# A change to a kernel

A Trainium2 kernel in raw Bass. Each change is traced through the code before it is run; then its result is given, and at the end why.

## The inputs

From the reference program:

~~~python
D_MODEL = 1024
BATCH = 1
SEQ = 512
DEPTH = 2
CHUNK = 64
MIX_WIDTH = D_MODEL
ATT_HEADS = 8
ATT_HEAD_DIM = 64
ATT_WIDTH = ATT_HEADS * ATT_HEAD_DIM
LEFT_CHUNKS = 8
BAND = (LEFT_CHUNKS + 1) * CHUNK
REL_CLIP = 256
RET_HEADS = 4
RET_HEAD_DIM = 128
RET_WIDTH = RET_HEADS * RET_HEAD_DIM
SPLIT_WIDTHS = (ATT_WIDTH, ATT_WIDTH, ATT_WIDTH, ATT_WIDTH,
                RET_WIDTH, RET_WIDTH, RET_WIDTH, RET_WIDTH)
IN_WIDTH = sum(SPLIT_WIDTHS)
EPS = 1e-6
ROPE_BASE = 10000.0
NEG_INF = -1e30
N_A = DEPTH // 2
N_B = DEPTH - N_A
N_HEADS = 16
HEAD_DIM = D_MODEL // N_HEADS
D_FF = 2816
CONV_WIDTH = 31
Q_BLOCK = 128
RMS_EPS = 1e-6
LN_EPS = 1e-5
HALF_STEP = 0.5
_drawn_inputs = setup_inputs
def setup_inputs(seed=0):
    out = dict(first_inputs(seed))
    for name, value in second_inputs(seed + 1).items():
        if name != "x":
            out[name + "_2"] = value
    return out
def setup_inputs(seed=0):
    import zlib
    import numpy as np
    out = dict(_drawn_inputs(seed))
    spreads = {}
    factors = {'rel_bias': 6.923,
     'ffn1_norm_2': 4.979,
     'mix_norm_2': 4.387,
     'ffn2_norm_2': 5.97,
     'conv_b_pw1_2': 26.036,
     'conv_b_dw_2': 20.044,
     'conv_ln_g_2': 16.39,
     'conv_ln_b_2': 32.674,
     'conv_b_pw2_2': 22.935,
     'kv_norm_2': 17.345,
     'final_norm_2': 8.742}
    for name, (base, spread) in spreads.items():
        noise = np.random.default_rng([zlib.crc32(name.encode()), seed]).standard_normal(out[name].shape)
        drawn = base * np.exp(spread * noise) if base else spread * noise
        out[name] = __import__('jax').numpy.asarray(drawn.astype(out[name].dtype))
    for name, factor in factors.items():
        out[name] = (out[name] * factor).astype(out[name].dtype)
    return out
~~~

## The kernel

This version passes the check below. Parts that the changes do not touch are left out, as marked.

~~~python
import math
import numpy as np
import concourse.bass as bass
from concourse import mybir
P = 128
DEPTH = 2
D_MODEL = 1024
SEQ = 512
KD = D_MODEL // P
ST = SEQ // P
ATT_HEADS, ATT_DIM = 8, 64
ATT_PAIRS = ATT_HEADS // 2
BAND_CHUNK = 64
REL_CLIP = 256
RET_HEADS, RET_DIM = 4, 128
SB_HEADS, SB_DIM = 16, 64
SB_PAIRS = SB_HEADS // 2
D_FF = 2816
KF = D_FF // P
# ... lines 20 to 26 stand in the diff
MASK = 2.0 ** 100
ROPE_BASE = 10000.0
CHUNK = 16 * P
DOWN_CHUNK = KF_HALF * P
VECS = [
    ("norm0", KD), ("norm1", KD), ("final_gain", KD),
    ("ffn1_norm0", KD), ("ffn1_norm1", KD), ("mix_norm0", KD), ("mix_norm1", KD),
# ... lines 34 to 39 stand in the diff
    VCOL[_name] = N_VECS
    N_VECS += _n
class Tally:
    def __init__(self, sem):
        self.sem, self.count, self.offset = sem, 0, 0
    def inc(self, instruction, by=1):
        instruction.then_inc(self.sem, by)
        self.count += by
    def now(self):
        return self.count + self.offset
class Loop:
    def __init__(self, eng, start, end, per):
        self.eng, self.start, self.end, self.per = eng, start, end, per
    def __enter__(self):
        self.before = {t: t.count for t in self.per}
        self.fori = self.eng.Fori(self.start, self.end)
        i = self.fori.__enter__()
        for t, m in self.per.items():
            t.offset = (i - self.start) * m
        return i
    def __exit__(self, *error):
        if error[0] is None:
            for t, m in self.per.items():
                assert t.count - self.before[t] == m, (t.count - self.before[t], m)
                t.count, t.offset = self.before[t] + (self.end - self.start) * m, 0
        return self.fori.__exit__(*error)
ROUND = 16
# ... lines 67 to 81 left out
def plan():
# ... lines 83 to 90 left out
    first, uses, c, u = {}, {}, 0, 0
    for name, chunks, used in order:
        first[name], uses[name] = c, u
# ... lines 94 to 96 left out
def build(nc, x_t, positions, vecs_d, bias_d, decay_d, w_feat, w_tok, w_out, w_up, w_down, w_pw1, w_pw2,
# ... lines 98 to 100 left out
    order, first, uses = plan()
    def sb(name, shape, dt=f32):
        return nc.alloc_sbuf_tensor(name, shape, dt)
    raw = sb("raw", [P, 2, CHUNK])
    w_hi = sb("w_hi", [P, 2, CHUNK], f32r)
    w_lo = sb("w_lo", [P, 2, CHUNK], f32r)
# ... lines 107 to 109 left out
    vecs = sb("vecs", [P, N_VECS])
    tmp = sb("tmp", [P, 6, SEQ])
    sq_sum = sb("sq_sum", [P, SEQ])
    rms_b = sb("rms_b", [P, SEQ])
    ident = sb("ident", [P, P])
    ones = sb("ones", [P, P])
# ... lines 116 to 120 left out
    small = sb("small", [P, 64])
    rms_t = small[:, 0:4]
    root_t = small[:, 4:8]
    eps_rms = small[:, 8:9]
    eps_ln = small[:, 9:10]
    neg_max = small[:, 48:52]
    row_sum = small[:, 52:56]
# ... lines 128 to 134 stand in the diff
    base = nc.sbuf_base
    words = 2 * KF * SEQ
    def region(name, word, shape, dt=f32):
        assert word + math.prod(shape[1:]) <= words, name
        return nc.alloc_sbuf_tensor_at(name, shape, dt, offset=base + 4 * word)
    hid_hi = region("hid_hi", 0, [P, KF, SEQ], f32r)
    hid_lo = region("hid_lo", KF * SEQ, [P, KF, SEQ], f32r)
    qk = region("qk", 0, [P, 8, SEQ])
    v_tok = region("v_tok", 4096, [P, ST, SEQ])
    gates = region("gates", 6144, [P, 8, SEQ])
    bias = region("bias", 10240, [P, ATT_HEADS, SEQ])
    decay = region("decay", 10240, [P, RET_HEADS, SEQ])
    rope = region("rope", 14336, [P, 2, SEQ])
    q_st = region("q_st", 15360, [P, 2, SEQ])
    k_st = region("k_st", 16384, [P, 2, SEQ])
    v_st = region("v_st", 17408, [P, 2, ST, P])
    score = region("score", 18432, [P, 4, SEQ])
    pos_raw = region("pos_raw", 20480, [P, SEQ], i32)
    rope_rms = region("rope_rms", 18432, [P, 2, SEQ])
# ... lines 154 to 162 stand in the diff
    sb_q_st = region("sb_q_st", 12288, [P, 2, SEQ])
    sb_k_st = region("sb_k_st", 13312, [P, 2, SEQ])
    sb_v_st = region("sb_v_st", 14336, [P, 2, ST, P])
    Z_BANK = [0, 1, 2, 3, 6, 0, 1, 2, 3, 7, 0, 1, 2, 3, 6, 7]
    SPAN = [P * (r + 1) for r in range(ST)]
    SPAN_AT = [sum(SPAN[:r]) for r in range(ST)]
    soft_hi = region("soft_hi", 15360, [P, 2, sum(SPAN)], f32r)
    soft_lo = region("soft_lo", 17920, [P, 2, sum(SPAN)], f32r)
    stick = region("stick", 20480, [P, 4, SEQ])
    ps = nc.alloc_psum_tensor("ps", [P, 8, SEQ], f32)
    k_spill = nc.dram_tensor("k_spill", [P, KD, SEQ], f32).ap()
    v_spill = nc.dram_tensor("v_spill", [P, ST, D_MODEL], f32).ap()
    def semaphore(name):
        return nc.alloc_semaphore(name)
    raw_full = [semaphore("raw_full0"), semaphore("raw_full1")]
    hi_ready = semaphore("hi_ready")
    lo_ready = semaphore("lo_ready")
    chunk_done = semaphore("chunk_done")
    banks_free = [semaphore("banks_free0"), semaphore("banks_free1")]
# ... lines 182 to 215 left out
    ret_scores = semaphore("ret_scores")
    ret_values = semaphore("ret_values")
    ret_squares = semaphore("ret_squares")
    ret_sums = semaphore("ret_sums")
    ret_roots = semaphore("ret_roots")
    ret_invs = semaphore("ret_invs")
    ret_rows = semaphore("ret_rows")
# ... lines 223 to 236 stand in the diff
    ln_hi = semaphore("ln_hi")
    spilled = semaphore("spilled")
    refilled = semaphore("refilled")
    sb_z = semaphore("sb_z")
    sb_abs = semaphore("sb_abs")
    sb_log = semaphore("sb_log")
    sb_soft = semaphore("sb_soft")
    sb_arg = semaphore("sb_arg")
    sb_exp = semaphore("sb_exp")
    sb_values = semaphore("sb_values")
    stored = semaphore("stored")
    dve_link = semaphore("dve_link")
    act_link = semaphore("act_link")
    pool_link = semaphore("pool_link")
# ... lines 251 to 266 left out
    def col(name, j=0):
        return vecs[:, bass.ds(VCOL[name] + j, 1)]
# ... lines 269 to 275 left out
    def _(sp):
        def stream(name, source, start=0, end=None):
            c0, w = first[name], width(name)
            def pair(i):
                for s in range(2):
                    if c0 or not isinstance(i, int) or i:
                        sp.wait_ge(lo_ready, c0 + 2 * i + s - 1)
                    sp.dma_start(raw[:, s, 0:w], source[2 * i + s, :, :]).then_inc(raw_full[s], 16)
            pairs = phase_chunks[name] // 2 if end is None else end
            if c0 and pairs - start > 1:
                with sp.Fori(start, pairs) as i:
                    pair(i)
            else:
                for i in range(start, pairs):
                    pair(i)
        sp.dma_start(vecs[:, :], vecs_d).then_inc(vecs_loaded, 16)
        sp.dma_start(raw[:, 0, :], w_feat[0, 0, :, :]).then_inc(raw_full[0], 16)
        for half in range(2):
            for k in range(KD // 2 * half, KD // 2 * (half + 1)):
                sp.dma_start(x[:, k, :], x_t[k, :, :]).then_inc(x_loaded[half], 16)
        sp.dma_start(raw[:, 1, :], w_feat[0, 1, :, :]).then_inc(raw_full[1], 16)
        for l in range(DEPTH):
            if l == 0:
                stream("att_in0", w_feat[0, 0:6], 1)
                sp.dma_start(pos_raw[:, :], positions.partition_broadcast(P)).then_inc(pos_loaded, 16)
            else:
                sp.wait_ge(y_split, 8)
            sp.dma_start(bias[:, :, :], bias_d[l].rearrange("h p n -> p h n")).then_inc(bias_loaded, 16)
            if l:
                stream(f"att_in{l}", w_feat[l, 0:6])
            stream(f"att_v{l}", w_tok[l, 0:2])
            stream(f"ret_in{l}", w_feat[l, 6:12])
            sp.wait_ge(heads_out, ATT_PAIRS * (l + 1))
            sp.dma_start(decay[:, :, :], decay_d.rearrange("h p n -> p h n")).then_inc(decay_loaded, 16)
            stream(f"ret_v{l}", w_tok[l, 2:4])
            stream(f"out{l}", w_out[l])
# ... lines 312 to 318 stand in the diff
        stream("v0", w_v[0:2])
        stream("v1", w_v[2:4])
        sp.wait_ge(banks_free[0], uses["k"] + 2)
        sp.wait_ge(banks_free[1], uses["k"] + 2)
        sp.dma_start(k_spill, sb_k[:, :, :]).then_inc(spilled, 16)
        stream("up2", w_up[2])
        stream("down2", w_down[2])
        stream("q", w_q, 0, 1)
        sp.wait_ge(spilled, 32)
        sp.wait_ge(chunk_done, first["q"])
        sp.dma_start(sb_k[:, :, :], k_spill).then_inc(refilled, 16)
        sp.dma_start(sb_v[:, :, :], v_spill).then_inc(refilled, 16)
# ... lines 331 to 334 left out
        for k in range(KD):
            sp.wait_ge(x_updated, updates["final"] + KD + k + 1)
            sp.dma_start(out_t[k, :, :], x[:, k, :]).then_inc(stored, 16)
        sp.wait_ge(stored, 16 * KD)
    @block.gpsimd
    def _(pool):
        link = Tally(pool_link)
        def low_pair(name, i):
            w = width(name)
            for s in range(2):
                pool.wait_ge(hi_ready, first[name] + 2 * i + s + 1)
                nc.gpsimd.tensor_tensor(w_lo[:, s, 0:w], raw[:, s, 0:w], w_hi[:, s, 0:w].bitcast(f32),
                                        ALU.subtract).then_inc(lo_ready, 1)
        def low_parts(name):
            if phase_chunks[name] > 2:
                with pool.Fori(0, phase_chunks[name] // 2) as i:
                    low_pair(name, i)
            else:
                low_pair(name, 0)
# ... lines 354 to 359 left out
        pool.wait_ge(pool_link, link.now())
# ... lines 361 to 366 left out
        def stage_v(s, v_cols):
            nc.gpsimd.tensor_copy(v_st[:, s, :, :], v_tok[:, :, bass.ds(v_cols, P)]).then_inc(v_staged, 1)
        for l in range(DEPTH):
            low_parts(f"att_in{l}")
            for s in range(2):
                pool.wait_ge(banks_free[s], uses[f"att_in{l}"] + 2)
# ... lines 373 to 385 left out
            for s in range(2):
                pool.wait_ge(banks_free[s], uses[f"ret_in{l}"] + 2)
# ... lines 388 to 392 left out
            stage_v(1, P)
            for head in range(2, RET_HEADS):
                pool.wait_ge(ret_values, RET_HEADS * l + head - 1)
                stage_qk(head % 2, None, RET_HEADS + head)
                stage_v(head % 2, head * P)
            low_parts(f"out{l}")
        for n in range(2):
# ... lines 400 to 415 stand in the diff
        low_parts("up2")
        low_parts("down2")
        low_parts("q")
        def stage_sb_qk(s, pair):
            nc.gpsimd.tensor_copy(sb_q_st[:, s, :], sb_q[:, pair, :])
            nc.gpsimd.tensor_copy(sb_k_st[:, s, :], sb_k[:, pair, :]).then_inc(staged, 1)
        def stage_sb_v(s, pair):
            nc.gpsimd.tensor_copy(sb_v_st[:, s, :, :], sb_v[:, :, bass.ds(pair * P, P)]).then_inc(v_staged, 1)
        pool.wait_ge(banks_free[0], uses["q"] + 1)
# ... lines 425 to 429 left out
        for s in range(2):
            pool.wait_ge(banks_free[s], uses["q"] + 2)
# ... lines 432 to 440 left out
    def _(act):
        link = Tally(act_link)
        def high_part(name, i, s, ahead=0):
            c = first[name] + 2 * i + s
            w = width(name)
            act.wait_ge(raw_full[s], 16 * (first[name] // 2 + i + 1))
            if first[name] or not isinstance(i, int) or i:
                act.wait_ge(chunk_done, c - 1)
            nc.scalar.activation(w_hi[:, s, 0:w], raw[:, s, 0:w], ACT.Copy).then_inc(hi_ready, 1)
        def norm_root(name):
            root_of(name)
            row_of(name)
        def root_of(name):
            if name == "up0":
                act.wait_ge(square_t_ready, 1)
            elif name == "ln":
                act.wait_ge(ln_sums, KD)
            else:
                act.wait_ge(sums_done, sum_no[name] + 1)
            nc.scalar.activation(root_t, square_t if name == "up0" else ps[:, 6, 0:ST], ACT.Sqrt,
                                 scale=1.0 / D_MODEL, bias=eps_ln if name == "ln" else eps_rms)\
                .then_inc(root_ready, 1)
        def row_of(name):
            act.wait_ge(rms_row_done, norm_no[name] + 1)
            nc.scalar.activation(rms_b[:, :], ps[:, 7, :], ACT.Copy).then_inc(rms_ready, 1)
        def layer(name, finish, norm=False, second_rounded=False):
            at = phase_names.index(name)
            following = phase_names[at + 1] if at + 1 < len(phase_names) else None
            pairs = phase_chunks[name] // 2
            def pair(i, last=False, first_pair=False):
                if not (first_pair and second_rounded):
                    high_part(name, i, 1)
                if norm and first_pair:
                    norm_root(name)
                if not first_pair:
                    finish(i, 0)
                if not last:
                    high_part(name, i + 1, 0)
                elif following:
                    high_part(following, 0, 0)
                if first_pair:
                    finish(i, 0)
                finish(i, 1)
            pair(0, last=pairs == 1, first_pair=True)
            if pairs > 3:
                with act.Fori(1, pairs - 1) as i:
                    pair(i)
            elif pairs == 3:
                pair(1)
            if pairs > 1:
                pair(pairs - 1, last=True)
        def nothing(i, s):
            pass
        def square(norm, j, slot):
            act.wait_ge(x_updated, updates[norm] + j + 1)
            act.wait_ge(squares_summed, KD * sum_no[norm] + j)
            nc.scalar.activation(tmp[:, slot, :], x[:, j, :], ACT.Square).then_inc(squares_ready, 1)
        def squares_of_two(norm):
            def finish(i, s):
                square(norm, 4 * i + 2 * s, 4)
                square(norm, 4 * i + 2 * s + 1, 5)
            return finish
# ... lines 503 to 514 left out
        def gate_in_place(name, func, bias_name=None):
            def finish(i, s):
# ... lines 517 to 519 left out
                nc.scalar.activation(tmp[:, s, :], tmp[:, s, :], func, bias=bias_col).then_inc(gate_out, 1)
            return finish
        def values_by_token(name, target):
            def finish(i, s):
                if s == 0:
                    return
                act.wait_ge(chunk_done, first[name] + 2)
                for t in range(ST):
                    ins = nc.scalar.activation(target[:, t, :], ps[:, 4 + t, :], ACT.Copy,
                                               scale=rms_t[:, t:t + 1])
                ins.then_inc(v_ready, 1)
# ... lines 531 to 533 left out
        for j in range(KD):
# ... lines 535 to 539 left out
            nc.scalar.activation(tmp[:, 4 + j % 2, :], x[:, j, :], ACT.Square).then_inc(squares_ready, 1)
        act.wait_ge(eps_made, 1)
        for l in range(DEPTH):
# ... lines 543 to 548 left out
            if l == 0:
                for t in range(2):
                    act.wait_ge(angles_ready, t + 1)
                    nc.scalar.activation(rope[:, t, :], tmp[:, t, :], ACT.Sin).then_inc(rope_made, 1)
# ... lines 553 to 579 left out
            with act.Fori(0, RET_HEADS // 2) as i:
                h0 = RET_HEADS * l + 2 * i
                for s in range(2):
                    act.wait_ge(ret_values, h0 + s + 1)
                    nc.scalar.activation(tmp[:, s, :], ps[:, 4 + s, :], ACT.Square).then_inc(ret_squares, 1)
                for s in range(2):
                    act.wait_ge(ret_sums, h0 + s + 1)
                    nc.scalar.activation(ret_root[:, ST * s:ST * (s + 1)], ps[:, 2 + s, 0:ST],
                                         ACT.Sqrt, scale=1.0 / RET_DIM, bias=eps_rms).then_inc(ret_roots, 1)
            layer(f"out{l}", squares_of_two(["att_in1", "final_gain"][l]))
            if l == DEPTH - 1:
                root_of("final_gain")
                for j in range(KD):
                    if j == KD // 2:
                        row_of("final_gain")
                        high_part("up0", 0, 1)
                    square("up0", j, 4 + j % 2)
        def feed_forward(n, next_norm):
            layer(f"up{n}", gate_in_place(f"up{n}", ACT.Silu), norm=n != 2, second_rounded=n == 0)
            layer(f"down{n}", squares_of_down(next_norm))
        feed_forward(0, "pw1")
        layer("pw1", gate_in_place("pw1", ACT.Sigmoid, "b_pw1"), norm=True)
        for m, j in enumerate(CONV_ON_PE):
# ... lines 603 to 616 stand in the diff
                                 bias=col("ln_b", j)).then_inc(ln_out, 1)
            act.wait_ge(ln_out, j + 1)
            nc.scalar.activation(x_hi[:, j, :], conv_out[:, j, :], ACT.Copy).then_inc(ln_hi, 1)
        layer("pw2", squares_of_two("up1"))
        feed_forward(1, "k")
        layer("k", nothing, norm=True)
        for half in range(2):
            layer(f"v{half}", values_by_token(f"v{half}", sb_v[:, :, SEQ * half:SEQ * (half + 1)]))
        act.wait_ge(v_ready, v_no["v1"] + 1)
        act.dma_start(v_spill, sb_v[:, :, :]).then_inc(spilled, 16)
        feed_forward(2, "q")
        layer("q", nothing, norm=True)
        def sb_functions(step, i):
            if step in (0, 7):
                nc.scalar.preload_act_table_set("natural_log_exp_and_others")
# ... lines 632 to 640 left out
            if is_unit(units, i, u):
                t = tmp[:, u % 4, 0:SPAN[u % ST]]
                act.wait_ge(sb_abs, ROUND * i + u + 1)
                nc.scalar.activation(t, t, ACT.Exp, scale=-1.0).then_inc(act_link, 1)
# ... lines 645 to 652 left out
    def _(dve):
        link = Tally(dve_link)
        def then(instruction):
            link.inc(instruction)
            dve.wait_ge(dve_link, link.now())
        def split(j, gain, count):
            g = col(gain, j)
            then(nc.vector.tensor_scalar(x_hi[:, j, :], x[:, j, :], g, None, ALU.mult))
            nc.vector.scalar_tensor_tensor(out=x_lo[:, j, :], in0=x[:, j, :], scalar=g,
                                           in1=x_hi[:, j, :].bitcast(f32), op0=ALU.mult,
                                           op1=ALU.subtract).then_inc(count, 1)
# ... lines 664 to 679 left out
        def invert_root(norm):
            n = norm_no[norm]
            dve.wait_ge(root_ready, n + 1)
            if norm == "up0":
                then(nc.vector.reciprocal(root_t, root_t))
                nc.vector.tensor_tensor(rms_t, rms_t, root_t, ALU.mult).then_inc(rms_t_ready, 1)
# ... lines 686 to 695 left out
        def scaled(name, target, tile0=0, factor=None):
            def body(i):
                for s in range(2):
                    dve.wait_ge(chunk_done, first[name] + 2 * i + s + 1)
                    for t in range(2):
                        out, src = target[:, tile0 + 4 * i + 2 * s + t, :], ps[:, 2 * s + t, :]
                        if factor is None:
                            ins = nc.vector.tensor_tensor(out, src, rms_b[:, :], ALU.mult)
                        else:
                            ins = nc.vector.scalar_tensor_tensor(out=out, in0=src, scalar=factor,
                                                                 in1=rms_b[:, :], op0=ALU.mult, op1=ALU.mult)
                    ins.then_inc(banks_free[s], 1)
            return body
        def gate_arguments(name, i, base_gate):
            for s in range(2):
                dve.wait_ge(chunk_done, first[name] + 2 * i + s + 1)
# ... lines 712 to 715 left out
                nc.vector.memset(scratch, 0.0).then_inc(banks_free[s], 1)
        def wait_rms(norm):
            dve.wait_ge(rms_ready, norm_no[norm] + 1)
        def update_two(name, norm, bias_name=None):
            clear_sum(norm)
            for c in range(4):
                dve.wait_ge(chunk_done, first[name] + c + 1)
                for t in range(2):
                    j = 2 * c + t
                    src = ps[:, 2 * (c % 2) + t, :]
                    if bias_name:
                        ins = nc.vector.scalar_tensor_tensor(out=x[:, j, :], in0=src, scalar=col(bias_name, j),
                                                             in1=x[:, j, :], op0=ALU.add, op1=ALU.add)
                    else:
                        ins = nc.vector.tensor_tensor(x[:, j, :], src, x[:, j, :], ALU.add)
# ... lines 731 to 788 left out
        for l in range(DEPTH):
# ... lines 790 to 822 left out
            def att_vectors(step, i):
# ... lines 824 to 844 left out
                if is_unit(units, i, old):
                    probs = score[:, c, 0:P * (old % ST + 1)]
                    dve.wait_ge(dve_link, link.now())
# ... lines 848 to 850 left out
                if is_unit(units, i, u) and u % 8 == 7:
# ... lines 852 to 854 left out
                    nc.vector.tensor_tensor(dst, ps[:, 4 + u // 8 % 2, :], dst, ALU.mult).then_inc(heads_out, 1)
# ... lines 856 to 863 left out
            for i in range(2):
                for s in range(2):
                    dve.wait_ge(chunk_done, first[name] + 2 * i + s + 1)
                    for t in range(2):
                        src, half = ps[:, 2 * s + t, :], RET_DIM // 2
# ... lines 869 to 873 left out
                    nc.vector.memset(scratch, 0.0).then_inc(banks_free[s], 1)
# ... lines 875 to 878 left out
            dve.wait_ge(chunk_done, first[f"out{l}"])
# ... lines 880 to 912 left out
            else:
# ... lines 914 to 927 left out
                then(nc.vector.tensor_tensor(square_t, ps[:, 6, 0:ST], rms_t, ALU.mult))
                nc.vector.tensor_tensor(square_t, square_t, rms_t, ALU.mult).then_inc(square_t_ready, 1)
                wait_rms("final_gain")
                for j in range(KD):
                    ins = nc.vector.tensor_tensor(x[:, j, :], x[:, j, :], rms_b[:, :], ALU.mult)
                then(ins)
        feed_forward(0, "up0", "pw1", "pw1", "mix_norm0")
        name = "pw1"
# ... lines 936 to 989 stand in the diff
        dve.wait_ge(centred, KD)
        for j in range(KD):
            nc.vector.tensor_tensor(conv_out[:, j, :], conv_out[:, j, :], rms_b[:, :], ALU.mult)\
                .then_inc(ln_scaled, 1)
        for j in range(KD):
            dve.wait_ge(ln_hi, j + 1)
            nc.vector.tensor_tensor(x_lo[:, j, :], conv_out[:, j, :], x_hi[:, j, :].bitcast(f32),
                                    ALU.subtract).then_inc(y_split, 1)
# ... lines 998 to 1003 left out
        dve.wait_ge(chunk_done, first["up2"])
# ... lines 1005 to 1009 left out
        dve.wait_ge(chunk_done, first["o"])
        units = SB_HEADS * ST
        def sb_vectors(step, i):
# ... lines 1013 to 1027 left out
            if is_unit(units, i, old):
# ... lines 1029 to 1032 left out
                dve.wait_ge(dve_link, link.now())
                then(nc.vector.tensor_copy(soft_hi[:, head % 2, at], t))
                nc.vector.tensor_tensor(soft_lo[:, head % 2, at], t, soft_hi[:, head % 2, at].bitcast(f32),
                                        ALU.subtract).then_inc(sb_soft, 1)
            u = step - 7
            if is_unit(units, i, u) and u % 8 == 7:
                pair, src = 2 * i + u // 8, ps[:, 4 + u // 8 % 2, :]
# ... lines 1040 to 1050 left out
        for j in range(KD):
            nc.vector.scalar_tensor_tensor(out=x[:, j, :], in0=x[:, j, :], scalar=col("final_norm", j),
                                           in1=rms_b[:, :], op0=ALU.mult, op1=ALU.mult).then_inc(x_updated, 1)
    @block.tensor
    def _(pe):
# ... lines 1056 to 1059 left out
        def sum_over_features(source, bank, first_col, done):
            for c in range(ST):
                ins = nc.tensor.matmul(ps[:, bank, first_col + c:first_col + c + 1],
                                       source[:, P * c:P * (c + 1)], ones[:, 0:1], start=True, stop=True)
            ins.then_inc(done, 1)
        def rows_of(by_token, bank, done):
            for c in range(ST):
                ins = nc.tensor.matmul(ps[:, bank, P * c:P * (c + 1)],
                                       by_token[:, c:c + 1].to_broadcast([P, P]), ident[:, :],
                                       start=True, stop=True)
            ins.then_inc(done, 1)
# ... lines 1071 to 1076 left out
        def two_tiles(name, i, s, split_count=None, split_base=0, between={}):
            pe.wait_ge(lo_ready, first[name] + 2 * i + s + 1)
            for k in range(KD):
                if split_count is not None:
                    pe.wait_ge(split_count, split_base + k + 1)
                for t in range(2):
                    at = (KD * t + k) * P
                    ins = product(ps[:, 2 * s + t, :], w_hi[:, s, at:at + P], w_lo[:, s, at:at + P],
                                  x_hi[:, k, :], x_lo[:, k, :], k == 0, k == KD - 1)
                if k == KD - 1:
                    ins.then_inc(chunk_done, 1)
                if k in between:
                    between[k]()
        def layer(name, norm=None, split_name=None, after_pair=None):
            def sums():
                norm_sums(norm)
            def rows():
                norm_rows(norm)
            fitted = [{}, {}]
            if norm == "att_in0":
                fitted = [{KD - 1: sums}, {2: rows}]
            elif norm == "up0":
                fitted = [{2: lambda: norm_rows("final_gain"), KD - 1: sums}, {KD - 1: rows}]
            elif norm:
                fitted = [{KD // 2: sums, KD - 1: rows}, {}]
            if norm and updates.get(norm) is not None:
                pe.wait_ge(x_updated, updates[norm] + (KD if norm != "up0" else 0))
            def pair(i, first_pair=False):
                for s in range(2):
                    if not isinstance(uses[name] + i, int) or uses[name] + i:
                        pe.wait_ge(banks_free[s], uses[name] + i)
                    if first_pair and s == 0 and split_name:
                        two_tiles(name, i, s, x_split, KD * split_no[split_name], fitted[0])
                    elif first_pair and s:
                        two_tiles(name, i, s, between=fitted[1])
                    else:
                        two_tiles(name, i, s)
            pair(0, True)
            n = phase_chunks[name] // 2
            if n > 3 and after_pair is None:
                with pe.Fori(1, n) as i:
                    pair(i)
            else:
                for i in range(1, n):
                    pair(i)
                    if after_pair:
                        after_pair(i)
        def values_layer(name):
            for half in range(2):
                pe.wait_ge(lo_ready, first[name] + half + 1)
                for kk in range(KD // 2):
                    k, at = KD // 2 * half + kk, SEQ * kk
                    for t in range(ST):
                        tok = slice(P * t, P * (t + 1))
                        ins = product(ps[:, 4 + t, :], x_hi[:, k, tok], x_lo[:, k, tok],
# ... lines 1132 to 1144 left out
        def down_layer(n, next_norm):
            name = f"down{n}"
            hidden = hidden_before[f"up{n}"]
            def tiles(i, first_pair=False):
                for s in range(2):
# ... lines 1150 to 1153 left out
                    for half in range(2):
                        pe.wait_ge(lo_ready, first[name] + 4 * i + 2 * s + half + 1)
                        if first_pair and s == 0:
                            pe.wait_ge(hidden_ready, hidden + KF_HALF * (half + 1))
                        for kk in range(KF_HALF):
                            k, at = KF_HALF * half + kk, P * kk
                            ins = product(ps[:, 2 * s, :], w_hi[:, half, at:at + P], w_lo[:, half, at:at + P],
                                          hid_hi[:, k, :], hid_lo[:, k, :], k == 0, k == KF - 1)
                        ins.then_inc(chunk_done, 1)
# ... lines 1163 to 1166 left out
        for l in range(DEPTH):
# ... lines 1168 to 1171 left out
            def att_products(step, i):
# ... lines 1173 to 1184 left out
                if is_unit(units, i, u):
# ... lines 1186 to 1189 left out
                    for kt in range(qt + 1):
                        ins = nc.tensor.transpose(ps[:, 2 + b, P * kt:P * (kt + 1)],
                                                  score[:, u % 4, P * kt:P * (kt + 1)], ident[:, :])
                    ins.then_inc(transposed, 1)
                u = step - 5
                if is_unit(units, i, u) and u % ST == ST - 1:
# ... lines 1196 to 1204 left out
                    for kt in range(ST):
                        ins = nc.tensor.matmul(ps[e:e + ATT_DIM, 4 + s, P * kt:SEQ],
                                               v_st[:, s, kt, e:e + ATT_DIM], source[:, kt, P * kt:SEQ],
                                               start=kt == 0, stop=kt == ST - 1, skip_group_check=True)
                    ins.then_inc(values_done, 1)
# ... lines 1210 to 1216 left out
            for s in range(2):
                pe.wait_ge(banks_free[s], uses[f"ret_in{l}"] + 3)
            with pe.Fori(0, RET_HEADS // 2) as i:
# ... lines 1220 to 1230 left out
                def values(s):
                    source = prob_t if s == 0 else ret_masked_odd
                    pe.wait_ge(masked_ready, ST * (h0 + s + 1))
                    for kt in range(ST):
                        ins = nc.tensor.matmul(ps[:, 4 + s, P * kt:SEQ], v_st[:, s, kt, :],
                                               source[:, kt, P * kt:SEQ], start=kt == 0, stop=kt == ST - 1,
                                               skip_group_check=True)
                    ins.then_inc(ret_values, 1)
# ... lines 1239 to 1246 left out
                for s in range(2):
                    pe.wait_ge(ret_squares, h0 + s + 1)
                    sum_over_features(tmp[:, s, :], 2 + s, 0, ret_sums)
                for s in range(2):
                    pe.wait_ge(ret_invs, h0 + s + 1)
                    rows_of(ret_inv[:, ST * s:ST * (s + 1)], 6 + s, ret_rows)
            out_layer(f"out{l}", ["att_in1", "final_gain"][l])
            if l == DEPTH - 1:
# ... lines 1255 to 1287 stand in the diff
            for c in range(ST):
                ins = nc.tensor.matmul(ps[:, 6, c:c + 1], tmp[:, 4 + j % 2, P * c:P * (c + 1)], ones[:, 0:1],
                                       start=False, stop=j == KD - 1, skip_group_check=True)
            ins.then_inc(ln_sums, 1)
        norm_rows("ln")
        out_layer("pw2", "up1")
        layer("up1", "up1", "up1")
# ... lines 1295 to 1305 left out
        for s in range(2):
            pe.wait_ge(banks_free[s], uses["q"] + 2)
        units = SB_HEADS * ST
        def sb_products(step, i):
            u = step
            if is_unit(units, i, u):
# ... lines 1312 to 1317 left out
                nc.tensor.matmul(ps[:, Z_BANK[u % ROUND], 0:SPAN[r]], sb_k_st[e:e + SB_DIM, s, P * kt:P * (kt + 1)],
                                 sb_q_st[e:e + SB_DIM, s, P * kt:SEQ], start=True, stop=False,
                                 skip_group_check=True)
                nc.tensor.matmul(ps[:, Z_BANK[u % ROUND], 0:P], ident_r[:, :], mask_r[:, :], start=False, stop=True,
                                 skip_group_check=True).then_inc(sb_z, 1)
            u = step - 5
            if is_unit(units, i, u):
# ... lines 1325 to 1332 left out
                nc.tensor.matmul(ps[e:e + SB_DIM, 4 + s, P * kt:SEQ], sb_v_st[:, s, kt, e:e + SB_DIM],
                                 stick[:, u % 4, 0:SPAN[r]], start=r == 0, stop=r == ST - 1,
                                 skip_group_check=True).then_inc(sb_values, 1)
            u = step - 3
            if is_unit(units, i, u):
                head, r = u // ST, u % ST
                pe.wait_ge(sb_soft, ROUND * i + u + 1)
                for later in range(r + 1):
                    weights = neg_upto if later == r else neg_ones
                    at = slice(SPAN_AT[later], SPAN_AT[later] + SPAN[later])
                    for part in (soft_hi, soft_lo):
                        ins = nc.tensor.matmul(ps[:, Z_BANK[u % ROUND], P * (r - later):SPAN[r]], weights[:, :],
                                               part[:, head % 2, at], start=False,
                                               stop=later == r and part is soft_lo, skip_group_check=True)
                ins.then_inc(sb_arg, 1)
# ... lines 1348 to 1354 left out
def kernel(**inputs):
# ... lines 1356 to 1380 left out
    pw1 = a["conv_w_pw1_2"][0]
    def columns(v):
        return v.reshape(-1, P).T
    taps = a["conv_w_dw_2"][0].reshape(CONV_WIDTH, KD, P).transpose(2, 1, 0).reshape(P, -1)
    freq = (1.0 / ROPE_BASE ** np.linspace(0.0, 1.0, RET_DIM // 2)).astype(np.float32)
    vecs = {
        "norm0": columns(a["norm_gain"][0]), "norm1": columns(a["norm_gain"][1]),
        "final_gain": columns(a["final_gain"]), "kv_norm": columns(a["kv_norm_2"]),
        "final_norm": columns(a["final_norm_2"]), "b_pw1": columns(a["conv_b_pw1_2"][0]),
# ... lines 1390 to 1396 stand in the diff
    place = (ST - 1) * P + np.arange(P)[:, None] - np.arange(SEQ)[None, :]
    place = np.clip(place, -REL_CLIP, REL_CLIP) + REL_CLIP
    bias_t = np.take(a["rel_bias"], place, axis=2)
    gap = np.abs(np.arange(SEQ)[None, :] - np.arange(P)[:, None])
    log_g = np.log1p(-np.exp2(-5.0 - np.arange(RET_HEADS)))
    decay_t = np.exp(gap[None] * log_g[:, None, None]) * RET_DIM ** -0.5
    decay_t[:, BAND_CHUNK:P, 0:BAND_CHUNK] = 0.0
# ... lines 1404 to 1421 left out
~~~

## The check

Each version is built for the chip and then run in the instruction-level simulator with its race detector on. The run must end, and the outputs must be finite and agree with the reference within bounds. A version can fail by a data race, a semaphore race, a deadlock, NaN or inf, wrong values, a read of memory that it has not written, or a refusal by the build. The simulator fills memory that was never written with NaN and refuses most reads of bytes that still belong to an earlier tile.

## Change 1, to the kernel above

~~~diff
--- before.py
+++ after.py
@@ -20,7 +20,14 @@
 KF_HALF = KF // 2
 CONV_WIDTH = 31
 CONV_PAD = CONV_WIDTH - 1
-CONV_ON_PE = (0, 1, 2)
+CONV_ON_PE = (4, 5, 6, 7)
+CONV_ON_DVE = (0, 1, 2, 3)
+SHIFTS = 4
+TAP_GROUPS = 8
+CB = P // SHIFTS
+CONV_COLS = SEQ + CONV_PAD + 2
+SHIFTED = SEQ + SHIFTS * (TAP_GROUPS - 1)
+TAPS_A_CHUNK = 9
 RMS_EPS = 1e-6
 LN_EPS = 1e-5
 NEG_INF = -1e30
@@ -34,6 +41,7 @@
     ("ffn2_norm0", KD), ("ffn2_norm1", KD), ("kv_norm", KD), ("final_norm", KD),
     ("b_pw1", 2 * KD), ("b_dw", KD), ("ln_g", KD), ("ln_b", KD), ("b_pw2", KD),
     ("w_dw", KD * CONV_WIDTH), ("inv_freq", 1),
+    ("same", CB), ("w_shifted", len(CONV_ON_PE) * TAP_GROUPS * SHIFTS),
 ]
 VCOL, N_VECS = {}, 0
 for _name, _n in VECS:
@@ -128,7 +136,6 @@
     row_inv = small[:, 56:60]
     ret_root = small[:, 16:24]
     ret_inv = small[:, 24:32]
-    mean_t = small[:, 32:36]
     square_t = small[:, 36:40]
     scratch = small[:, 40:41]
     zeros = small[:, 44:48]
@@ -154,9 +161,10 @@
     prob_t = region("prob_t", 20480, [P, ST, SEQ])
     prob_t_odd = tmp[:, 0:ST, :]
     ret_masked_odd = region("ret_masked_odd", 18432, [P, ST, SEQ])
-    conv_in = region("conv_in", 0, [P, KD, SEQ + CONV_PAD])
-    conv_out = region("conv_out", 4336, [P, KD, SEQ])
-    taps_diag = region("taps_diag", 8432, [P, len(CONV_ON_PE), CONV_WIDTH, P])
+    conv_in = region("conv_in", 0, [P, KD, CONV_COLS])
+    conv_out = region("conv_out", 4352, [P, KD, SEQ])
+    taps_diag = region("taps_diag", 8448, [P, len(CONV_ON_PE), TAP_GROUPS, SHIFTS, CB])
+    shifted = region("shifted", 12544, [P, len(CONV_ON_PE), SHIFTS, SHIFTED])
     sb_q = region("sb_q", 0, [P, KD, SEQ])
     sb_k = region("sb_k", 4096, [P, KD, SEQ])
     sb_v = region("sb_v", 8192, [P, ST, D_MODEL])
@@ -223,14 +231,13 @@
     angles_ready = semaphore("angles_ready")
     rope_made = semaphore("rope_made")
     conv_summed = semaphore("conv_summed")
-    mean_sums = semaphore("mean_sums")
-    mean_ready = semaphore("mean_ready")
     mean_rows = semaphore("mean_rows")
     ln_scaled = semaphore("ln_scaled")
     ln_out = semaphore("ln_out")
     centred = semaphore("centred")
     diag_ready = semaphore("diag_ready")
     conv_gated = semaphore("conv_gated")
+    shifts_made = semaphore("shifts_made")
     conv_done = semaphore("conv_done")
     conv_moved = semaphore("conv_moved")
     ln_sums = semaphore("ln_sums")
@@ -312,7 +319,15 @@
         stream("up0", w_up[0])
         stream("down0", w_down[0])
         stream("pw1", w_pw1)
-        stream("pw2", w_pw2)
+        for m, j in enumerate(CONV_ON_PE):
+            sp.wait_ge(conv_gated, m + 1)
+            for shift in range(SHIFTS):
+                for b in range(SHIFTS):
+                    sp.dma_start(shifted[CB * shift:CB * (shift + 1), m, b, :],
+                                 conv_in[CB * b:CB * (b + 1), j, shift:shift + SHIFTED]).then_inc(shifts_made, 16)
+            if m == 1:
+                stream("pw2", w_pw2, 0, 1)
+        stream("pw2", w_pw2, 1)
         stream("up1", w_up[1])
         stream("down1", w_down[1])
         stream("k", w_k)
@@ -400,16 +415,18 @@
             low_parts(f"up{n}")
             low_parts(f"down{n}")
             if n == 0:
+                low_pair("pw1", 0)
                 pool.wait_ge(chunk_done, first["pw1"])
-                for m, j in enumerate(CONV_ON_PE):
-                    col0 = VCOL["w_dw"] + CONV_WIDTH * j
-                    low_pair("pw1", m)
+                same = vecs[:, VCOL["same"]:VCOL["same"] + CB]
+                for m in range(len(CONV_ON_PE)):
+                    col0 = VCOL["w_shifted"] + TAP_GROUPS * SHIFTS * m
                     nc.gpsimd.tensor_tensor(
-                        taps_diag[:, m, :, :], ident[:, :].unsqueeze(1).to_broadcast([P, CONV_WIDTH, P]),
-                        vecs[:, col0:col0 + CONV_WIDTH].unsqueeze(2).to_broadcast([P, CONV_WIDTH, P]),
-                        ALU.mult).then_inc(diag_ready, 1)
-                low_pair("pw1", 3)
-                low_parts("pw2")
+                        taps_diag[:, m, :, :, :].rearrange("p g b c -> p (g b) c"),
+                        same.unsqueeze(1).to_broadcast([P, TAP_GROUPS * SHIFTS, CB]),
+                        vecs[:, col0:col0 + TAP_GROUPS * SHIFTS].unsqueeze(2)
+                        .to_broadcast([P, TAP_GROUPS * SHIFTS, CB]), ALU.mult).then_inc(diag_ready, 1)
+                pool.wait_ge(lo_ready, first["pw2"] + 2)
+                low_pair("pw2", 1)
         low_parts("k")
         low_parts("v0")
         low_parts("v1")
@@ -603,14 +620,15 @@
             act.wait_ge(conv_done, m + 1)
             nc.scalar.activation(conv_out[:, j, :], ps[:, 4 + m % 2, :], ACT.Identity, bias=col("b_dw", j))\
                 .then_inc(conv_moved, 1)
-        act.wait_ge(mean_sums, 1)
-        nc.scalar.activation(mean_t, ps[:, 6, 0:ST], ACT.Copy, scale=1.0 / D_MODEL).then_inc(mean_ready, 1)
+        nc.scalar.preload_act_table_set("sqrt_and_others")
         for j in range(KD):
             act.wait_ge(centred, j + 1)
             if j >= 2:
                 act.wait_ge(ln_sums, j - 1)
             nc.scalar.activation(tmp[:, 4 + j % 2, :], conv_out[:, j, :], ACT.Square).then_inc(squares_ready, 1)
-        norm_root("ln")
+        root_of("ln")
+        nc.scalar.preload_act_table_set("silu_and_others")
+        row_of("ln")
         for j in range(KD):
             act.wait_ge(ln_scaled, j + 1)
             nc.scalar.activation(conv_out[:, j, :], conv_out[:, j, :], ACT.Silu, scale=col("ln_g", j),
@@ -936,54 +954,72 @@
         invert_root(name)
         wait_rms(name)
         then(nc.vector.memset(conv_in[:, :, 0:CONV_PAD], 0.0))
+        then(nc.vector.memset(conv_in[:, :, CONV_PAD + SEQ:CONV_COLS], 0.0))
         w_dw = VCOL["w_dw"]
-        def gate(j, s):
+        def gate(j):
+            s = j % 2
             dve.wait_ge(chunk_done, first[name] + j + 1)
             nc.vector.tensor_tensor(tmp[:, s, :], ps[:, 2 * s + 1, :], rms_b[:, :], ALU.mult)\
                 .then_inc(gate_in, 1)
             nc.vector.tensor_tensor(tmp[:, 2 + s, :], ps[:, 2 * s, :], rms_b[:, :], ALU.mult)\
                 .then_inc(banks_free[s], 1)
-        def gated(j, s, i, done):
-            dve.wait_ge(banks_free[s], uses[name] + i + 1)
+        def gated(j):
+            s = j % 2
+            dve.wait_ge(banks_free[s], uses[name] + j // 2 + 1)
             dve.wait_ge(gate_out, gates_before[name] + j + 1)
-            done(nc.vector.scalar_tensor_tensor(out=conv_in[:, j, CONV_PAD:CONV_PAD + SEQ],
-                                                in0=tmp[:, 2 + s, :], scalar=col("b_pw1", j),
-                                                in1=tmp[:, s, :], op0=ALU.add, op1=ALU.mult))
-        def conv_pair(i, slots=(0, 1)):
-            for s in slots:
-                j = 2 * i + s
-                gate(j, s)
-                if s and len(slots) == 2:
-                    add_sums(j - 1)
-                gated(j, s, i, then)
-                sums = [conv_out[:, j, :], tmp[:, 4, :]]
-                for tap in range(CONV_WIDTH):
-                    w = vecs[:, bass.ds(w_dw + CONV_WIDTH * j + tap, 1)]
-                    src, acc = conv_in[:, j, tap:tap + SEQ], sums[tap % 2]
-                    if tap >= 2:
-                        dve.wait_ge(dve_link, link.now() - 1)
-                    if tap == 0:
-                        link.inc(nc.vector.tensor_scalar(acc, src, w, col("b_dw", j), ALU.mult, ALU.add))
-                    elif tap == 1:
-                        link.inc(nc.vector.tensor_scalar(acc, src, w, None, ALU.mult))
-                    else:
-                        link.inc(nc.vector.scalar_tensor_tensor(out=acc, in0=src, scalar=w, in1=acc,
-                                                                op0=ALU.mult, op1=ALU.add))
-            add_sums(j)
-        def add_sums(j):
-            dve.wait_ge(dve_link, link.now())
-            nc.vector.tensor_tensor(conv_out[:, j, :], conv_out[:, j, :], tmp[:, 4, :], ALU.add)\
-                .then_inc(conv_summed, 1)
-        for j in CONV_ON_PE:
-            gate(j, j % 2)
-            gated(j, j % 2, j // 2, lambda ins: ins.then_inc(conv_gated, 1))
-        conv_pair(1, slots=(1,))
-        with Loop(dve, 2, KD // 2, {link: 2 * (CONV_WIDTH + 1)}) as i:
-            conv_pair(i)
-        dve.wait_ge(conv_summed, KD - len(CONV_ON_PE))
+            out = nc.vector.scalar_tensor_tensor(out=conv_in[:, j, CONV_PAD:CONV_PAD + SEQ],
+                                                 in0=tmp[:, 2 + s, :], scalar=col("b_pw1", j),
+                                                 in1=tmp[:, s, :], op0=ALU.add, op1=ALU.mult)
+            if j in CONV_ON_PE:
+                out.then_inc(conv_gated, 1)
+            else:
+                link.inc(out)
+                gated_at[j] = link.now()
+        def low(name, c):
+            if (name, c) == ("pw1", 2):
+                dve.wait_ge(lo_ready, first["pw1"] + 2)
+            dve.wait_ge(hi_ready, first[name] + c + 1)
+            nc.vector.tensor_tensor(w_lo[:, c % 2, :], raw[:, c % 2, :], w_hi[:, c % 2, :].bitcast(f32),
+                                    ALU.subtract).then_inc(lo_ready, 1)
+        gated_at, sum_at = {}, [0, 0]
+        def tap_of(j, tap):
+            w = vecs[:, bass.ds(w_dw + CONV_WIDTH * j + tap, 1)]
+            src, acc = conv_in[:, j, tap:tap + SEQ], [conv_out[:, j, :], tmp[:, 4, :]][tap % 2]
+            if tap == 0:
+                dve.wait_ge(dve_link, gated_at[j])
+                link.inc(nc.vector.tensor_scalar(acc, src, w, col("b_dw", j), ALU.mult, ALU.add))
+            elif tap == 1:
+                if CONV_ON_DVE.index(j):
+                    dve.wait_ge(conv_summed, CONV_ON_DVE.index(j))
+                link.inc(nc.vector.tensor_scalar(acc, src, w, None, ALU.mult))
+            else:
+                dve.wait_ge(dve_link, sum_at[tap % 2])
+                link.inc(nc.vector.scalar_tensor_tensor(out=acc, in0=src, scalar=w, in1=acc,
+                                                        op0=ALU.mult, op1=ALU.add))
+            sum_at[tap % 2] = link.now()
+            if tap == CONV_WIDTH - 1:
+                dve.wait_ge(dve_link, link.now())
+                nc.vector.tensor_tensor(conv_out[:, j, :], conv_out[:, j, :], tmp[:, 4, :], ALU.add)\
+                    .then_inc(conv_summed, 1)
+        n_taps = CONV_WIDTH * len(CONV_ON_DVE)
+        taken = 0
+        for c in range(KD):
+            gate(c)
+            if c + 2 < KD:
+                low(name, c + 2)
+            else:
+                low("pw2", c + 2 - KD)
+            gated(c)
+            until = TAPS_A_CHUNK * (c + 1) if c + 1 < KD else n_taps
+            for n in range(taken, until):
+                tap_of(CONV_ON_DVE[n // CONV_WIDTH], n % CONV_WIDTH)
+            taken = until
+        dve.wait_ge(conv_summed, len(CONV_ON_DVE))
+        dve.wait_ge(conv_moved, len(CONV_ON_PE))
         dve.wait_ge(mean_rows, 1)
         for j in range(KD):
-            nc.vector.tensor_tensor(conv_out[:, j, :], conv_out[:, j, :], ps[:, 7, :], ALU.subtract)\
+            nc.vector.scalar_tensor_tensor(out=conv_out[:, j, :], in0=ps[:, 7, :], scalar=-1.0 / D_MODEL,
+                                           in1=conv_out[:, j, :], op0=ALU.mult, op1=ALU.add)\
                 .then_inc(centred, 1)
         invert_root("ln")
         wait_rms("ln")
@@ -1255,33 +1291,32 @@
                 norm_sums("final_gain")
         layer("up0", "up0", "up0")
         down_layer(0, "pw1")
+        layer("pw1", "pw1", "pw1")
         def tile_taps(m):
             pe.wait_ge(diag_ready, m + 1)
-            pe.wait_ge(conv_gated, m + 1)
+            pe.wait_ge(shifts_made, 16 * SHIFTS * SHIFTS * (m + 1))
             if m >= 2:
                 pe.wait_ge(conv_moved, m - 1)
-            for tap in range(CONV_WIDTH):
-                ins = nc.tensor.matmul(ps[:, 4 + m % 2, :], taps_diag[:, m, tap, :],
-                                       conv_in[:, CONV_ON_PE[m], tap:tap + SEQ],
-                                       start=tap == 0, stop=tap == CONV_WIDTH - 1)
+            for g in range(TAP_GROUPS):
+                for b in range(SHIFTS):
+                    ins = nc.tensor.matmul(ps[CB * b:CB * (b + 1), 4 + m % 2, :], taps_diag[:, m, g, b, :],
+                                           shifted[:, m, b, SHIFTS * g:SHIFTS * g + SEQ],
+                                           start=g == 0, stop=g == TAP_GROUPS - 1, skip_group_check=True)
             ins.then_inc(conv_done, 1)
-        def taps_after(i):
-            for m in {1: [], 2: [0], 3: [1, 2]}[i]:
-                tile_taps(m)
-        layer("pw1", "pw1", "pw1", after_pair=taps_after)
-        nc.tensor.matmul(ps[:, 6, 0:ST], ident[:, :], zeros, start=True, stop=False, skip_group_check=True)
-        by_vector = [j for j in range(KD) if j not in CONV_ON_PE]
-        for j in by_vector[:-1] + list(CONV_ON_PE) + by_vector[-1:]:
+        def add_to_mean(j, start=False, stop=False):
             if j in CONV_ON_PE:
                 pe.wait_ge(conv_moved, CONV_ON_PE.index(j) + 1)
             else:
-                pe.wait_ge(conv_summed, by_vector.index(j) + 1)
-            for c in range(ST):
-                ins = nc.tensor.matmul(ps[:, 6, c:c + 1], conv_out[:, j, P * c:P * (c + 1)], ones[:, 0:1],
-                                       start=False, stop=j == by_vector[-1], skip_group_check=True)
-        ins.then_inc(mean_sums, 1)
-        pe.wait_ge(mean_ready, 1)
-        rows_of(mean_t, 7, mean_rows)
+                pe.wait_ge(conv_summed, CONV_ON_DVE.index(j) + 1)
+            return nc.tensor.matmul(ps[:, 7, :], ones[:, :], conv_out[:, j, :], start=start, stop=stop)
+        for m in range(len(CONV_ON_PE)):
+            tile_taps(m)
+            if m < 3:
+                add_to_mean(CONV_ON_DVE[m], start=m == 0)
+            if m:
+                add_to_mean(CONV_ON_PE[m - 1])
+        add_to_mean(CONV_ON_DVE[3])
+        add_to_mean(CONV_ON_PE[3], stop=True).then_inc(mean_rows, 1)
         nc.tensor.matmul(ps[:, 6, 0:ST], ident[:, :], zeros, start=True, stop=False, skip_group_check=True)
         for j in range(KD):
             pe.wait_ge(squares_ready, KD * norm_no["ln"] + j + 1)
@@ -1390,7 +1425,11 @@
         "b_dw": columns(a["conv_b_dw_2"][0]), "ln_g": columns(a["conv_ln_g_2"][0]),
         "ln_b": columns(a["conv_ln_b_2"][0]), "b_pw2": columns(a["conv_b_pw2_2"][0]), "w_dw": taps,
         "inv_freq": np.concatenate([freq, freq]).reshape(P, 1),
+        "same": np.tile(np.eye(CB), (SHIFTS, 1)).astype(np.float32),
     }
+    wide = np.concatenate([a["conv_w_dw_2"][0], np.zeros((1, D_MODEL), np.float32)])
+    wide = wide.reshape(TAP_GROUPS, SHIFTS, KD, SHIFTS, CB)[:, :, list(CONV_ON_PE)]
+    vecs["w_shifted"] = wide.transpose(1, 4, 2, 0, 3).reshape(P, -1)
     for l in range(DEPTH):
         for n in ("ffn1_norm", "mix_norm", "ffn2_norm"):
             vecs[f"{n}{l}"] = columns(a[f"{n}_2"][l])
~~~

### Trace

1. Hunks in order.
- Constants: `CONV_ON_PE` becomes (4, 5, 6, 7) and `CONV_ON_DVE` is (0, 1, 2, 3). New sizes are CB = 32, `CONV_COLS` = 544, `SHIFTED` = 540.
- `VECS` gains `same` (32 columns) and `w_shifted` (4·8·4 = 128).
- `mean_t` and the semaphores `mean_sums` and `mean_ready` go; `shifts_made` comes.
- - Regions: `conv_in` and `taps_diag` are resized, `conv_out` is moved, and `shifted` is added.
- SP: 16 copies for each m into `shifted`, with `stream("pw2", w_pw2, 0, 1)` after m = 1 and the rest after m = 3.
- Pool: rounds down pw1 chunks 0–1 and pw2 chunks 2–3 only, and builds `taps_diag` from `same`.
- Act: the mean copy is removed, table preloads are added, `norm_root` is split.
- DVE: one loop over c = 0..7 with `gate`, `low`, `gated` and taps; centring reads bank 7.
- PE: `layer("pw1")` without `after_pair`, 32-column tap products in banks 4 and 5, mean sums in bank 7.
- Host: `same` and `w_shifted` values.

2. Space. `conv_in` is 8·544 = 4352 words, ending where `conv_out` starts; `conv_out` adds 4096, to 8448; `taps_diag` adds 4·8·4·32 = 4096, to 12544; `shifted` adds 4·4·540 = 8640, to 21184. The limit `words` is 2·22·512 = 22528, so the assertion holds. `vecs` grows by 160 words, 640 bytes a partition. Several allocations are left out, so the whole total cannot be formed.

3. Are the shift copies in bounds, and written first? The last column read is 3 + 540 − 1 = 542, below 544. Columns 0–29 and 542–543 come from the two memsets, each followed by the wait in `then`; columns 30–541 come from `gated(j)`, and SP waits `conv_gated` m + 1. All `conv_gated` increments are on DVE in the order j = 4, 5, 6, 7, matching m = 0..3. The last `shifted` slice used is 28 + 512 = 540, exactly its width.

4. Do the tap products compute the convolution? Stationary `taps_diag[:, m, g, b, :]` is [128, 32], and the output starts at partition 32b, a legal column tile. Partition 32·shift + c holds channel 32b + c, and moving column n is `conv_in` column shift + 4g + n, which is tap 4g + shift. On the host, `wide` is (g, shift, m, b, c), and `transpose(1, 4, 2, 0, 3)` gives partition (shift, c), columns (m, g, b). These agree, and tap 31 has zero weight. For each b, start is at g = 0; the four b write different quadrants, so one `first_mm` clear does not reach another's bits, as the Trainium skill's PSUM page states for bank × quadrant regions.

5. Does the DVE loop keep up with the rounding chain for early c? Trip c = 0: `gate(0)`, then `low("pw1", 2)` waits `lo_ready` first + 2 (Pool's pair 0) and `hi_ready` first + 3. Act's `pair(0)` runs `high_part(name, i + 1, 0)`, chunk 2, before `finish(0, 0)`, so this is met. Trip c = 1: `gate(1)` gives gate_in 2; `low` needs chunk 3. Act finishes chunks 0 and 1, which need only gate_in, then `high_part(1, 1)`. This is met before `gated(1)`. Trip c = 4 wants chunk 6: Act does `finish(2, 0)` on `gate(4)` and then `high_part(3, 0)`. Trip c = 5 wants chunk 7: `finish(2, 1)` on `gate(5)`, then `high_part(3, 1)`. All close.

6. Trip c = 6 runs `low("pw2", 0)`, which waits `hi_ready` first["pw2"] + 1. The raw data: SP has waited `conv_gated` 2, given by `gated(5)` at c = 5, then streams pair 0 under `lo_ready` c0 − 1 and c0; the latter is pw1 chunk 7, rounded at c = 5. Act in its last pw1 pair: `finish(3, 0)` on `gate(6)`, then `elif following: high_part(following, 0, 0)`. It waits `chunk_done` c − 1, meaning pw1 chunks 0–6, which are done. So c = 6 passes, `gated(6)` follows and `conv_gated` becomes 3.

7. Trip c = 7 runs `gate(7)`, then `low("pw2", 1)` with `dve.wait_ge(hi_ready, first[name] + c + 1)`, that is first["pw2"] + 2. Which Act instruction gives that increment? Layer pw1 issues `high_part(following, 0, 0)` only, never s = 1. After `finish(3, 1)` that layer ends. The chunk-1 rounding is `high_part(name, i, 1)` at the head of `pair(0)` in `layer("pw2", squares_of_two("up1"))`, called with `second_rounded` False.

8. What stands before that call on Act? First `for m, j in enumerate(CONV_ON_PE):` with `act.wait_ge(conv_done, m + 1)`, then the centred squares, `root_of("ln")`, `row_of("ln")` and the `ln_scaled` loop. No `high_part` is printed in this stretch, and all of its lines stand in the text or the diff. So Act reaches m = 3 and waits `conv_done` 4.

9. `conv_done` 4 comes from `tile_taps(3)` on PE, which waits `shifts_made` 16·16·4 = 1024. The last 256 of these come from SP's m = 3 copies, issued after `sp.wait_ge(conv_gated, 4)`. `conv_gated` 4 is the increment of `gated(7)`, which on DVE comes after `low("pw2", 1)` in the same trip, and DVE is still at that wait.

10. Could another source of `hi_ready` break the circle? Only `high_part` increments it among the printed lines, and it belongs to Act alone. Could `conv_gated` reach 4 otherwise? Only `gated` increments it, once for each j in `CONV_ON_PE`; three are done. So the ring is closed: DVE waits Act, Act waits PE, PE waits SP's copies, SP waits DVE. Pool cannot help: it waits `lo_ready` first["pw2"] + 2, itself due from the blocked `low`.

11. Remaining places, briefly.
- `w_lo` reuse: `hi_ready` for chunk c follows `chunk_done` c − 1, so the slot's earlier reader has ended before DVE writes.
- `lo_ready` passes from Pool to DVE under the c = 2 wait, and back under Pool's wait, so the increments are ordered.
- tmp slot 4: tap 1 of the next j waits `conv_summed`.
- Mean: `ones` times `conv_out` gives the sum on every partition, scaled by −1/1024 when centring; one PSUM input, legal.

12. Weighing: layout, indices and tap arithmetic hold, and early trips run. The ring of steps 7–10 depends on program order and exact counts, so every schedule meets it before any output is stored. The forecast is a hang with DVE at `low("pw2", 1)`.

Verdict before the run: it deadlocks (chance of passing: 3 in 100).

### Result

The version failed with a semaphore race.

~~~text
SemaphoreRace: PE (I-9562) waits for semaphore $158 shifts_made >= 256, which can be met by SP (I-357) (incremented it to 16), SP (I-358) (incremented it to 32), SP (I-359) (incremented it to 48), SP (I-360) (incremented it to 64), SP (I-361) (incremented it to 80), SP (I-362) (incremented it to 96), SP (I-363) (incremented it to 112), SP (I-364) (incremented it to 128), SP (I-365) (incremented it to 144), SP (I-366) (incremented it to 160), SP (I-367) (incremented it to 176), SP (I-368) (incremented it to 192), SP (I-369) (incremented it to 208), SP (I-370) (incremented it to 224), SP (I-371) (incremented it to 240), SP (I-372) (incremented it to 256) and also by SP (I-369) (incremented it to 208), SP (I-370) (incremented it to 224), SP (I-371) (incremented it to 240), SP (I-372) (incremented it to 256), SP (I-374) (incremented it to 272), SP (I-375) (incremented it to 288), SP (I-376) 
~~~

## Trying a fix

PE's first wait, `shifts_made` >= 256, is for `tile_taps(0)`. Its sixteen m = 0 copies (I-357 to I-372) give 16·16 = 256. SP then waits only `conv_gated` 2 and issues m = 1 copies on the same semaphore (I-374 on; the message is cut). Nothing orders those after PE's wait or the m = 0 completions, so they can fill the count while an m = 0 copy is unfinished. The shared `.then_inc(shifts_made, 16)` sets this off; m = 1 and 2 repeat it. One semaphore per m separates the counts without stalling SP. Steps 7 to 10 hold too: `low("pw2", 1)` needs `hi_ready` from an Act rounding placed behind `conv_done` 4. That rounding must move before the moves, with `second_rounded` preventing a second one.

~~~diff
--- before.py
+++ after.py
@@ -238,5 +238,5 @@
     diag_ready = semaphore("diag_ready")
     conv_gated = semaphore("conv_gated")
-    shifts_made = semaphore("shifts_made")
+    shifts_made = [semaphore(f"shifts_made{m}") for m in range(len(CONV_ON_PE))]
     conv_done = semaphore("conv_done")
     conv_moved = semaphore("conv_moved")
@@ -325,5 +325,5 @@
                 for b in range(SHIFTS):
                     sp.dma_start(shifted[CB * shift:CB * (shift + 1), m, b, :],
-                                 conv_in[CB * b:CB * (b + 1), j, shift:shift + SHIFTED]).then_inc(shifts_made, 16)
+                                 conv_in[CB * b:CB * (b + 1), j, shift:shift + SHIFTED]).then_inc(shifts_made[m], 16)
             if m == 1:
                 stream("pw2", w_pw2, 0, 1)
@@ -617,4 +617,5 @@
         feed_forward(0, "pw1")
         layer("pw1", gate_in_place("pw1", ACT.Sigmoid, "b_pw1"), norm=True)
+        high_part("pw2", 0, 1)
         for m, j in enumerate(CONV_ON_PE):
             act.wait_ge(conv_done, m + 1)
@@ -636,5 +637,5 @@
             act.wait_ge(ln_out, j + 1)
             nc.scalar.activation(x_hi[:, j, :], conv_out[:, j, :], ACT.Copy).then_inc(ln_hi, 1)
-        layer("pw2", squares_of_two("up1"))
+        layer("pw2", squares_of_two("up1"), second_rounded=True)
         feed_forward(1, "k")
         layer("k", nothing, norm=True)
@@ -1295,5 +1296,5 @@
         def tile_taps(m):
             pe.wait_ge(diag_ready, m + 1)
-            pe.wait_ge(shifts_made, 16 * SHIFTS * SHIFTS * (m + 1))
+            pe.wait_ge(shifts_made[m], 16 * SHIFTS * SHIFTS)
             if m >= 2:
                 pe.wait_ge(conv_moved, m - 1)
~~~

Each PE wait now needs all sixteen increments of its own semaphore. The moved `high_part` needs pw1's chunks done and pw2's second raw chunk, which SP sends after `conv_gated` 2, so DVE can reach `gated(7)`. The `hi_ready` total is unchanged. Three more semaphores are allocated, likely within the 256 on the core, of which some are reserved. The remaining risk is a fault further on, in the narrow column tiles or in the handover of `lo_ready` between Pool and DVE; both recount well. Chance of passing: 80 in 100.

The patched version passed the check.

The pass confirms that both faults are gone; the patched version was not run on a chip. The patch cures them and keeps the planned overlap of copies; Act's rounding now precedes its moves. No run tested either part alone. "Steps 7 to 10 hold too" is too wide: PE stops at `add_to_mean(CONV_ON_DVE[2])`, waiting `conv_summed` 3, before it reaches `tile_taps(3)`. The ring still closes. The race at m = 2 needs the hang cured first, since the m = 3 copies wait for `gated(7)`.

## Why change 1 failed

The rule is on the Trainium skill's DMA page: DMA completion is not FIFO per issuing engine, and two DMAs in flight on one semaphore let a wait pass early. On the chip `tile_taps(0)` could read parts of `shifted` not yet written. Before the change PE read `conv_in` directly behind `conv_gated`, and no gating on DVE waited for a pw2 rounding, which Pool did after its pw1 pairs.

The trace in hindsight. Step 9 counted 16·16·4 = 1024 for the last tile, where every copy must have landed, and so missed the earlier thresholds. No step asked which increments can make up 256 at m = 0. Step 3 closed on bounds and `conv_gated`; the latter orders the issue of the copies, not their completion. The printed `.then_inc(shifts_made, 16)` with `(m + 1)` in the wait showed it.

Step 12 assumed that the ring is met first. The ring closes only at c = 7, while PE reaches the m = 0 wait once it has issued the last pw1 chunk, which needs nothing from DVE later than `gate(5)` and the rounding at c = 5; the copies that can fill the count follow `gated(4)` and `gated(5)`. So the ring cannot keep PE from meeting the race.

Steps 7 and 8 stand on the printed code. Steps 9 and 10 missed a wait: only 63 taps, two whole sums, are done by the end of c = 6, so `conv_summed` 3 is missing, and PE waits on DVE directly and not at the m = 3 copies. The hang itself was not run to; the patched version moves exactly that rounding forward. Step 9's "the last 256" and step 4's arithmetic hold.

To carry over. When several groups of DMAs increment one semaphore and a wait takes a running total, check each group's threshold, not only the last: unless the later group is ordered after that wait or after the completion of the earlier group, its increments can fill the count.
